# Token mixer followed by a routed expert layer and final normalisation

A Trainium2 kernel in raw Bass, and a series of changes to it. Each change is traced through the code, then its result is given.

The expert part runs eight pairs of experts, and each pair takes 24 weight loads through an eight-slot `ring` filled by the sync engine. For every load the scalar engine rounds a high part and raises `hi_done`, the vector engine subtracts it for a low part and raises `lo_done`, and the tensor engine multiplies and raises `eaten`; the two `split` functions run four loads ahead. Gate and up products build in `pa[0]` and `pa[1]`, and down products in `p45`. `p67` serves both the transposed hidden rows and the `combine` results, which the vector engine adds into `acc` while the next pair, if there is one, is under way. Each of these four engines walks the same 24 steps in its own program order, and semaphore counts that grow with the pair index `i` order the engines against each other.

## The inputs

The reference program's inputs, by name, type and shape:

~~~text
x_prompt: float32 [1, 128, 1024]
x_sample: float32 [1, 512, 1024]
state_lru: float32 [1, 1, 2, 512]
state_hgrn: float32 [1, 1, 2, 4, 128, 128]
c: float32 [1, 1024]
c_ctx: float32 [1024]
w_ada: float32 [1, 1024, 6144]
b_ada: float32 [1, 6144]
norm_mix: float32 [1, 1024]
w_in: float32 [1, 1024, 3584]
conv_w: float32 [1, 4, 512]
conv_b: float32 [1, 512]
lru_wa: float32 [1, 2, 8, 64, 64]
lru_ba: float32 [1, 2, 512]
lru_wx: float32 [1, 2, 8, 64, 64]
lru_bx: float32 [1, 2, 512]
lru_lambda: float32 [1, 2, 512]
norm_lru: float32 [1, 512]
hgrn_gamma: float32 [2, 2, 512]
norm_hgrn: float32 [1, 128]
w_out: float32 [1, 1024, 1024]
norm_ffn: float32 [1, 1024]
w_router: float32 [1, 1024, 16]
w_gate: float32 [1, 16, 1024, 1024]
w_up: float32 [1, 16, 1024, 1024]
w_down: float32 [1, 16, 1024, 1024]
norm_final: float32 [1024]
~~~

## The kernel

This version passes the check below. Parts that the changes do not touch are left out, as marked.

~~~python
import numpy as np
import concourse.bass as bass
from concourse import mybir
from contextlib import ExitStack
F32 = mybir.dt.float32
F32R = mybir.dt.float32r
I32 = mybir.dt.int32
U32 = mybir.dt.uint32
ALU = mybir.AluOpType
ACT = mybir.ActivationFunctionType
AX = mybir.AxisListType
P = 128
D = 1024
KT = D // P
TS, TP = 512, 128
T = TS + TP
NT = T // P
GRID_W = 64
ROWS = TS // GRID_W
CONV_W, CONV_LEFT = 4, 2
LT = 4
HEADS = 4
DK = 128
NE = 16
CS, CP = 2 * TS // NE, 2 * TP // NE
CE = CS + CP
PAIRS = NE // 2
EPS = 1e-6
SLOTS = 8
LEAF = 16
LEVELS = (64, 32, 16)
QSCALE = float(DK) ** -0.5
GELU_C = 0.7978845608028654
ROWS_OF = dict(c=8, c_ctx=8, norm_mix=8, conv_w=16, conv_b=4, lru_ba=8, lru_bx=8, lru_lambda=8,
               norm_lru=4, hgrn_gamma=16, norm_hgrn=1, norm_ffn=8, state_lru=8)
ROW0, _at = {}, 0
for _name, _rows in ROWS_OF.items():
    ROW0[_name] = _at
    _at += _rows
N_PARAM = _at
N_MODT = 6 * KT
PAIR_LOADS = [(e, kind, half, kq) for e, kind, half in
              ((0, "g", 0), (0, "u", 0), (0, "g", 1), (0, "u", 1), (1, "g", 0), (1, "u", 0),
               (1, "g", 1), (1, "u", 1), (0, "d", 0), (0, "d", 1), (1, "d", 0), (1, "d", 1))
              for kq in range(2)]
NL = len(PAIR_LOADS)
KQ = KT // 2
ROWS_E = (CE, P)
AT_S = (0, CS)
AT_P = (CS, 0)
AHEAD_M, AHEAD_E = 2, 4
COMBINE_AT = 3
IN_Q, IN_FF, IN_FB, IN_V, IN_OG = 2, 3, 4, 5, 6
def plan():
    def ada(c):
        return [("ada", c, kq) for kq in range(2)]
    s = sum((ada(c) for c in range(4)), []) + [("mods", 0)]
    s += [("xT", k) for k in range(KT)]
    s += [("xr", j) for j in range(LT)] + [("gr", j) for j in range(LT)]
    head0 = [("in", 0, g) for g in (IN_Q, IN_OG, IN_FF, IN_FB, IN_V)]
    for j in range(LT):
        s += ada(4 + 2 * j) + ada(5 + 2 * j)
        s += [("gate", j, d, g) for d in range(2) for g in range(2)]
        s += [("lru", j)]
    s += [("mods", 1), ("lru_sq",)] + head0[:2] + [("lru_norm",)] + head0[2:]
    later = {h: [("in", h, g) for g in (IN_Q, IN_OG, IN_FF, IN_FB, IN_V)] for h in range(1, HEADS)}
    later[HEADS] = []
    for h in range(HEADS):
        todo = later[h + 1]
        for d in range(2):
            mine, todo = todo[:3], todo[3:]
            for step in range(4):
                s += [("prep", h, d, step)]
                if step < len(mine):
                    s += [mine[step]]
            s += [("scores", h, d), ("out", h, d)]
        s += [("head_sq", h), ("head_norm", h)]
    return s
STREAMED = ("ada", "xr", "gr", "in")
STAGES = plan()
LOADS = [x for x in STAGES if x[0] in STREAMED] + [("out", half, kq) for half in range(2) for kq in range(2)]
LOAD_AT = {what: n for n, what in enumerate(LOADS)}
N_PRE = len(LOADS)
N_SPLIT = N_PRE - 4
PLAN = [("split", 0)]
for _x in STAGES:
    if _x[0] in STREAMED and LOAD_AT[_x] + 1 < N_SPLIT:
        PLAN.append(("split", LOAD_AT[_x] + 1))
    PLAN.append(_x)
RINGED = ("xT", "xr", "gr", "gate", "lru_norm", "in", "head_norm")
USE = {what: n for n, what in enumerate([x for x in PLAN if x[0] in RINGED])}
N_USE = len(USE)
FULL_AT = {what: n for n, what in enumerate([x for x in PLAN if x[0] in RINGED and x[0] not in STREAMED])}
N_FULL = len(FULL_AT)
def program(nc, x_prompt, x_sample, state_lru, state_hgrn, c, c_ctx, w_ada, b_ada, norm_mix, w_in,
# ... lines 96 to 98 left out
    h_rows = nc.dram_tensor("h_rows", [T, D], F32).ap()
    ctx = ExitStack()
    with ctx:
        ctx.enter_context(nc.allow_non_contiguous_dma(reason="small per-head and per-block tiles"))
        def sb(name, shape, dt=F32):
            return ctx.enter_context(nc.sbuf_tensor(name, shape, dt))
        def sem(name):
            return ctx.enter_context(nc.semaphore(name))
        with nc.sbuf_tensor("ring", [P, SLOTS, 2048], F32) as ring:
# ... lines 108 to 121 left out
        csr = sb("csr", [P, KT, 4], F32R)
        sp = sb("sp", [P, 6, 8])
        lb = sb("lb", [P, 8])
        oml = sb("oml", [P, 8])
        dgam = sb("dgam", [P, 8])
        lru_last = sb("lru_last", [P, 2, LT])
        lru_last_r = sb("lru_last_r", [8, P])
        decay = sb("decay", [P, NT])
        stat = sb("stat", [P, 4, NT])
        w_rt = sb("w_rt", [P, KT, NE])
        sm = sb("sm", [P, 2, 4])
        aff = sb("aff", [P, 2, NE])
        slot_s = sb("slot_s", [P, 2, 8])
        slot_p = sb("slot_p", [32, 8])
        slot_q = sb("slot_q", [CE, 2, 8])
        row_s = sb("row_s", [P, PAIRS + 1], I32)
        row_p = sb("row_p", [32, PAIRS + 1], I32)
        now_s = sb("now_s", [P, 1], I32)
        now_p = sb("now_p", [32, 1], I32)
        def phase(*parts):
            with ExitStack() as over:
                got = [over.enter_context(nc.sbuf_tensor(name or f"skip{n}", [P, size], dt))
                       for n, (name, size, dt) in enumerate(parts)]
            return [g for g, (name, _, _) in zip(got, parts) if name]
        hi_m, hTh, hTl, yT_, reg_c, reg_d, reg_e = phase(
            ("hi_m", AHEAD_M * 2048, F32R), ("hTh", KT * T, F32R), ("hTl", KT * T, F32R),
            ("yT", KT * T, F32), ("reg_c", 6400, F32), ("reg_d", 5120, F32), ("reg_e", 2048, F32))
        (acc_,) = phase((None, 9216, F32), ("acc", NT * D, F32))
        (hi_e, g2b, xsTh, xsTl, hTah, hTal, sel_s_, g2a, xg_s_, xg_p_, hid0, hid1, outv, sel_p_,
         out_h, out_l, outp_h, outp_l, hTbh, hTbl) = phase(
            ("hi_e", AHEAD_E * 2048, F32R), ("g2b", D, F32), (None, NT * D, F32),
            ("xsTh", KT * (CE + P), F32R), ("xsTl", KT * (CE + P), F32R), ("hidAh", KT * CE, F32R), ("hidAl", KT * CE, F32R),
            ("sel_s", TS, F32R), ("g2a", D, F32), ("xg_s", D, F32), ("xg_p", D, F32), ("hid0", D, F32), ("hid1", D, F32),
            ("outv", D, F32), ("sel_p", P, F32R), (None, 128, F32),
            ("out_h", D, F32R), ("out_l", D, F32R), ("outp_h", D, F32R), ("outp_l", D, F32R), (None, D, F32),
            ("hidBh", D, F32R), ("hidBl", D, F32R))
# ... lines 158 to 166 left out
        XP = ROWS * (GRID_W + 3) + TP + 3
# ... lines 168 to 174 left out
        W = [reg_c[:, (3 + m) * T:(4 + m) * T] for m in range(7)]
# ... lines 176 to 192 left out
        idxf_p = reg_e[0:NE, 896:944]
        g2r = [g2a, g2b]
        xsT = [[t[:, 0:KT * CE].rearrange("p (k n) -> p k n", k=KT),
                t[:, KT * CE:].rearrange("p (k n) -> p k n", k=KT)] for t in (xsTh, xsTl)]
# ... lines 197 to 202 left out
        def f(ap):
            return ap.bitcast(F32)
        def wm(n, part):
            a = (n % AHEAD_M) * 2048
            return ring_lo[:, n % SLOTS, :] if part else hi_m[:, a:a + 2048]
        def we(j, part):
            a = (j % AHEAD_E) * 2048
            return ring_lo[:, (N_PRE + j) % SLOTS, :] if part else hi_e[:, a:a + 2048]
        def ps(name):
            return ctx.enter_context(nc.psum_tensor(name, [P, 1024], F32))
        pa = [ps("pa0"), ps("pa1")]
        p45, p67 = ps("p45"), ps("p67")
        s_par, s_x, s_wbd, s_consts = sem("params_loaded"), sem("x_loaded"), sem("gate_weights_loaded"), sem("consts_made")
        s_zero, pads_zero = sem("gate_weights_zeroed"), sem("conv_padding_zeroed")
# ... lines 217 to 269 left out
        def col(name, i=0):
            return pv[:, ROW0[name] + i:ROW0[name] + i + 1]
        def cols(name, a=0, b=None):
            n = ROWS_OF[name] if b is None else b
            return pv[:, ROW0[name] + a:ROW0[name] + n]
        def flat(ap):
            names = "abcdef"[:len(ap.shape)]
            return ap.rearrange(f"{' '.join(names)} -> ({' '.join(names)})") if len(names) > 1 else ap
# ... lines 278 to 280 left out
        def seq(ap, d):
            if d == 0:
                return [(slice(0, T), ap[:, 0:T])]
            return [(slice(0, TS), ap[:, 0:TS][:, ::-1]), (slice(TS, T), ap[:, TS:T][:, ::-1])]
        block = ctx.enter_context(nc.Block())
        @block.sync
        def _(sp_eng):
# ... lines 288 to 301 left out
            def pair(i):
                for j, (e, kind, half, kq) in enumerate(PAIR_LOADS):
                    n = N_PRE + j
                    if isinstance(i, int) and j < SLOTS:
                        if n - SLOTS < N_SPLIT:
                            sp_eng.wait_ge(eaten, n - SLOTS + 1)
                        else:
                            sp_eng.wait_ge(wo_used, n - SLOTS - N_SPLIT + 1)
                    else:
                        sp_eng.wait_ge(eaten, i * NL + N_SPLIT + j - SLOTS + 1)
                    wsrc = {"g": w_gate, "u": w_up, "d": w_down}[kind][0]
                    src = wsrc[bass.ds(i * 2 + e, 1), kq * 512:(kq + 1) * 512, half * 512:(half + 1) * 512]
                    sp_eng.dma_start(ring[:, n % SLOTS, :].rearrange("p (k n) -> p k n", k=KQ),
                                     src.rearrange("o (k p) n -> p (o k) n", p=P)).then_inc(loaded[n % SLOTS], 16)
            pair(0)
            with sp_eng.Fori(1, PAIRS) as i:
                pair(i)
            for i in range(NT):
# ... lines 320 to 324 left out
        def _(pool):
# ... lines 326 to 365 left out
            def gather():
                pool.indirect_dma_start(xg_s, None, h_rows, bass.IndirectOffsetOnAxis(now_s[:, :], 0)).then_inc(g_s, 16)
                pool.indirect_dma_start(xg_p, None, h_rows, bass.IndirectOffsetOnAxis(now_p[:, :], 0)).then_inc(g_p, 16)
            gather()
            with pool.Fori(0, PAIRS - 1) as i:
# ... lines 371 to 373 left out
                gather()
            pool.wait_ge(g_s, 16 * PAIRS)
            pool.wait_ge(g_p, 16 * PAIRS)
            pool.wait_ge(st_dma, 16 * (1 + 2 * HEADS))
        @block.tensor
        def _(pe):
            def mm(out, lhsT, rhs, start=True, stop=True, **kw):
                return nc.tensor.matmul(out, lhsT, rhs, start=start, stop=stop, **kw)
            def wait_pa(n):
                if n >= 2:
                    pe.wait_ge(empty[n % 2], n // 2)
            def three(out, stat, mov, first, last):
                mm(out, stat[0], mov[0], first, False)
                mm(out, stat[0], mov[1], False, False)
                return mm(out, stat[1], mov[0], False, last)
            def project(item):
                n, ld = USE[item], LOAD_AT[item]
                pe.wait_ge(lo_done, ld + 1)
                wait_pa(n)
                for k in range(KT):
                    w = [wm(ld, part)[:, k * P:(k + 1) * P] for part in range(2)]
                    for a, b in ((0, TS), (TS, T)):
                        r = three(pa[n % 2][:, a:b], w, [hT[0][:, k, a:b], hT[1][:, k, a:b]], k == 0, k == KT - 1)
                r.then_inc(eaten, 1)
# ... lines 398 to 402 left out
            for item in PLAN:
                kind = item[0]
                if kind == "ada":
# ... lines 406 to 410 left out
                    for k in range(KQ):
                        for part in range(2):
                            r = mm(p67[0:4, 0:512], csr[:, kq * KQ + k, :], wm(ld, part)[:, k * 512:(k + 1) * 512],
                                   kq == 0 and k == 0 and part == 0, kq == 1 and k == KQ - 1 and part == 1)
                    r.then_inc(eaten, 1)
                    if kq == 1:
                        pe.wait_ge(adr_done, ch + 1)
                        for m in range(4):
                            mt = 4 * ch + m
                            r = nc.tensor.transpose(p45[:, 4 * mt:4 * mt + 4], ada_row[:, m * P:(m + 1) * P], ident[0:4, 0:4])
                        r.then_inc(ada_ps, 1)
                elif kind == "xT":
# ... lines 423 to 455 left out
                elif kind == "scores":
# ... lines 457 to 460 left out
                    if u == 0:
                        pe.wait_ge(lst_done, 1)
                        pe.wait_ge(mods_done, 2)
                    if d == 0 and h >= 1:
                        pe.wait_ge(hy, h)
                    for n in range(NT):
                        r = nc.tensor.transpose(p67[:, n * P:(n + 1) * P], vT[:, n * P:(n + 1) * P], ident[:, :])
                    r.then_inc(vt_ps, 1)
                    for n in range(NT):
                        if n >= 2:
                            pe.wait_ge(sc_done, NT * u + n - 1)
                        elif u >= 1:
                            pe.wait_ge(o_done, u)
                        dst = p45[:, 512 * (n % 2):512 * (n % 2) + P]
                        at = n * P
                        mm(dst, W[4][:, at:at + P], W[3][:, at:at + P])
# ... lines 477 to 489 left out
                elif kind == "out":
# ... lines 491 to 495 left out
                    for n in range(NT):
                        a = n * P
                        mm(p45[:, a:a + P], v_tok[:, a:a + P], scT[:, a:a + P], True, n == NT - 1)
                        if n < NT - 1:
                            st = s0[u % 2] if n == 0 else s123[n - 1]
                            mm(p45[:, a:a + P], st, W[5][:, a:a + P], False, True)
                    r = mm(p45[:, 4 * P:5 * P], v_tok[:, 4 * P:5 * P], scT[:, 4 * P:5 * P])
                    r.then_inc(o_ps, 1)
                elif kind == "head_norm":
# ... lines 505 to 518 left out
            def y_tile(i):
                m = N_USE + 6 + i
                wait_pa(m)
                if i == 0:
                    pe.wait_ge(hy, HEADS)
                for half in range(2):
                    for k in range(KT):
                        ld = LOAD_AT[("out", half, k // KQ)]
                        if i == 0 and k % KQ == 0:
                            pe.wait_ge(loaded[ld % SLOTS], 16 * (ld // SLOTS + 1))
                        r = mm(pa[m % 2][:, half * 512:half * 512 + 512], yT[:, k, i * P:(i + 1) * P],
                               ring[:, ld % SLOTS, (k % KQ) * 512:(k % KQ + 1) * 512], k == 0, k == KT - 1)
                        if i == NT - 1 and k % KQ == KQ - 1 and (half, k) != (1, KT - 1):
                            r.then_inc(wo_used, 1)
                r.then_inc(full, 1)
# ... lines 534 to 536 left out
            def h_turn(i):
                pe.wait_ge(h_ready, i + 1)
                if i == 0:
                    pe.wait_ge(o_done, 2 * HEADS)
                if i >= 1:
                    pe.wait_ge(ht_done, i)
                for k in range(KT):
                    r = nc.tensor.transpose(p45[:, k * P:(k + 1) * P], h_tok[i % 2][:, k * P:(k + 1) * P], ident[:, :])
                r.then_inc(ht_ps, 1)
            def route(i):
                pe.wait_ge(ht_done, i + 1)
                if i >= 1:
                    pe.wait_ge(at_done, i)
                for k in range(KT):
                    r = mm(p67[:, 0:NE], h2T[i % 2][:, k * P:(k + 1) * P], w_rt[:, k, :], k == 0, k == KT - 1)
                r.then_inc(lg_ps, 1)
                pe.wait_ge(aff_done, i + 1)
                nc.tensor.transpose(p67[0:NE, 512:512 + P], aff[:, i % 2, :], ident[:, :]).then_inc(at_ps, 1)
# ... lines 555 to 568 left out
            for m, src in enumerate((idxf_s, val_s)):
                for odd in range(2):
                    mm(p45[64 * odd:64 * odd + 64, 8 * m:8 * m + 8], src, ident[0:NE, odd:NE:2])
            mm(p45[0:32, 16:24], idxf_p[:, 16:48], ident[0:NE, 0:NE:2], True, False)
            mm(p45[0:32, 16:24], idxf_p[:, 0:32], ident[0:NE, 1:NE:2], False, True)
            for m, src in enumerate((idxf_p, val_p)):
                for e in range(2):
                    r = mm(p45[AT_P[e]:AT_P[e] + CP, 24 + 8 * m:32 + 8 * m], src[:, 16:32], ident[0:NE, e:NE:2])
            r.then_inc(slots_ps, 1)
            def turn_rows(i, first):
                pe.wait_ge(g_s, 16 * (i + 1))
                pe.wait_ge(g_p, 16 * (i + 1))
                for k in range(KT):
                    r = nc.tensor.transpose(pa[0][:, k * P:(k + 1) * P], xg_s[:, k * P:(k + 1) * P], ident[:, :])
                r.then_inc(xs_ps, 1)
                for k in range(KT):
                    r = nc.tensor.transpose(pa[1][:, k * 32:(k + 1) * 32], xg_p[:, k * P:(k + 1) * P], ident[0:32, 0:32])
                r.then_inc(xs_ps, 1)
                pe.wait_ge(xs_ps, i * 2 + 2)
                pe.sem_inc(xg_used, 1)
# ... lines 589 to 592 left out
            def load(i, j):
                e, kind, half, kq = PAIR_LOADS[j]
                pe.wait_ge(lo_done, i * NL + N_SPLIT + j + 1)
                hcols = slice(half * 512, half * 512 + 512)
                out = (p45 if kind == "d" else pa["gu".index(kind)])[0:ROWS_E[e], hcols]
                for k in range(KQ):
                    kk_ = kq * KQ + k
                    st = [(hidT[e][part] if kind == "d" else xsT[part][e])[:, kk_, 0:ROWS_E[e]] for part in range(2)]
                    r = three(out, st, [we(j, part)[:, k * 512:(k + 1) * 512] for part in range(2)],
                              kk_ == 0, kk_ == KT - 1)
                r.then_inc(eaten, 1)
            def turn_hidden(e):
                n = ROWS_E[e]
                for k in range(KT):
                    r = nc.tensor.transpose(p67[:, k * P:k * P + n], hid[e][:, k * P:(k + 1) * P], ident[0:n, 0:n])
                r.then_inc(ht2_ps, 1)
            def combine(i, t):
                if t == 0:
                    pe.wait_ge(sel_done, i + 1)
                    pe.wait_ge(out_done, i * 4 + 4)
                else:
                    pe.wait_ge(cb_done, i * NT + t)
                for half in range(2):
                    sl = sel_s[:, t * P:(t + 1) * P] if t < NT - 1 else sel_p
                    for part in range(2):
                        ro = (out_s if t < NT - 1 else out_p)[part][:, half * 512:half * 512 + 512]
                        r = mm(p67[:, half * 512:half * 512 + 512], sl, ro, part == 0, part == 1)
                r.then_inc(cb_ps, 1)
            def pair(i, first, last):
                pe.wait_ge(xs_done, i * 2 + 2)
                for j in range(NL):
                    if j == 8:
                        pe.wait_ge(hid_done, i * 4 + 1)
                    if j == 10:
                        pe.wait_ge(hid_done, i * 4 + 2)
                        if not first:
                            pe.wait_ge(cb_done, i * NT)
                        turn_hidden(0)
                    if j == 16:
                        pe.wait_ge(ht2_done, i * 2 + 1)
                    if j == 18:
                        pe.wait_ge(hid_done, i * 4 + 4)
                        turn_hidden(1)
                    if j == 19 and not last:
                        turn_rows(i + 1, False)
                    if j == 20:
                        pe.wait_ge(ht2_done, i * 2 + 2)
                        pe.wait_ge(ov_done, i * 4 + 1)
                    if j == 22:
                        pe.wait_ge(ov_done, i * 4 + 2)
                    load(i, j)
                    if not first and COMBINE_AT <= j < COMBINE_AT + NT:
                        combine(i - 1, j - COMBINE_AT)
            pair(0, True, False)
            with pe.Fori(1, PAIRS - 1) as i:
                pair(i, False, False)
            pair(PAIRS - 1, False, True)
            pe.wait_ge(ht2_done, PAIRS * 2)
            for t in range(NT):
                combine(PAIRS - 1, t)
        @block.scalar
        def _(act):
            steps = [0]
            def chain(ins):
                steps[0] += 1
                ins.then_inc(act_step, 1)
                act.wait_ge(act_step, steps[0])
            def A(out, in_, f, **kw):
                return nc.scalar.activation(out, in_, f, **kw)
# ... lines 662 to 682 left out
            def pa_of(item):
                n = USE[item]
                if item[0] in STREAMED:
                    act.wait_ge(eaten, LOAD_AT[item] + 1)
                else:
                    act.wait_ge(full, FULL_AT[item] + 1)
                return pa[n % 2], empty[n % 2]
# ... lines 690 to 832 left out
            def squares(i):
                act.wait_ge(acc_done, i + 1)
                A(h_tok[i % 2], acc[:, i, :], ACT.Square, accum_out=stat[:, 0, i:i + 1]).then_inc(ss2, 1)
                act.wait_ge(h_sc, i + 1)
                A(stat[:, 2, i:i + 1], stat[:, 1, i:i + 1], ACT.Sqrt).then_inc(h_std, 1)
            def turn_out(i):
                act.wait_ge(h_ready, i + 1)
                dst = h_rows[i * P:(i + 1) * P, :]
                act.dma_start(dst, h_tok[i % 2]).then_inc(h_store[i % 2], 16)
                act.wait_ge(ht_ps, i + 1)
                if i >= 2:
                    act.wait_ge(lg_ps, i - 1)
                A(h2T[i % 2], p45[:, :], ACT.Copy).then_inc(ht_done, 1)
            def softmax_exp(i):
                act.wait_ge(mx_done, i + 1)
                A(aff[:, i % 2, :], p67[:, 0:NE], ACT.Exp, bias=sm[:, i % 2, 0:1],
                  accum_out=sm[:, i % 2, 1:2]).then_inc(ex_done, 1)
# ... lines 850 to 855 left out
            for g in range(2):
# ... lines 857 to 860 left out
                top, bottom = (0, 1) if g == 0 else (1, 0)
                A(g2r[top][0:CS, :], pa[m % 2][0:CS, :], ACT.Copy)
                A(g2r[bottom][CS:P, :], pa[m % 2][CS:P, :], ACT.Copy).then_inc(empty[m % 2], 1)
                act.wait_ge(empty[m % 2], m // 2 + 1)
            act.sem_inc(g2_done, 1)
            def split(i, j):
                n = N_PRE + j
                act.wait_ge(loaded[n % SLOTS], i * (NL // SLOTS * 16) + 16 * (n // SLOTS + 1))
                act.wait_ge(eaten, i * NL + N_SPLIT + j - AHEAD_E + 1)
                A(we(j, 0), ring[:, n % SLOTS, :], ACT.Copy).then_inc(hi_done, 1)
            def silu(i, m):
                e, half = m // 2, m % 2
                act.wait_ge(eaten, i * NL + N_SPLIT + 4 * m + 4)
                hc = slice(half * 512, half * 512 + 512)
                A(hid[e][:, hc], pa[0][0:ROWS_E[e], hc], ACT.Silu).then_inc(silu_done, 1)
            def hidden_high(i, e):
                act.wait_ge(ht2_ps, i * 2 + e + 1)
                n = ROWS_E[e]
                A(hidT[e][0][:, :, 0:n], p67[:, :].rearrange("p (k n) -> p k n", k=KT)[:, :, 0:n],
                  ACT.Copy).then_inc(hth_done, 1)
            def rows_high(i):
                act.wait_ge(xs_ps, i * 2 + 1)
                src = pa[0][:, :].rearrange("p (k e n) -> p k e n", k=KT, e=2)
                for e in range(2):
                    r = A(xsT[0][e][:, :, AT_S[e]:AT_S[e] + CS], src[:, :, e, :], ACT.Copy)
                r.then_inc(xsh_done, 1)
                act.wait_ge(xs_ps, i * 2 + 2)
                src = pa[1][:, 0:KT * 32].rearrange("p (k e n) -> p k e n", k=KT, e=2)
                for e in range(2):
                    r = A(xsT[0][e][:, :, AT_P[e]:AT_P[e] + CP], src[:, :, e, :], ACT.Copy)
                r.then_inc(xsh_done, 1)
            def out_high(i, m):
                e, half = m // 2, m % 2
                act.wait_ge(ov_done, i * 4 + m + 1)
                hc = slice(half * 512, half * 512 + 512)
                rs = slice(AT_S[e], AT_S[e] + CS)
                A(out_s[0][rs, hc], outv[rs, hc], ACT.Copy)
                rs = slice(AT_P[e], AT_P[e] + CP)
                A(out_p[0][rs, hc], outv[rs, hc], ACT.Copy).then_inc(oh_done, 1)
            act.wait_ge(x0_done, 1)
            rows_high(0)
            for j in range(AHEAD_E):
                split(0, j)
            def pair(i, first, last):
                for j in range(NL):
                    if j in (3, 7, 11, 15):
                        silu(i, j // 4)
                    if j == 10:
                        hidden_high(i, 0)
                    if j == 18:
                        hidden_high(i, 1)
                    if j in (17, 19, 21):
                        out_high(i, (j - 17) // 2)
                    if not first and j == 0:
                        out_high(i - 1, 3)
                    if j == 19 and not last:
                        rows_high(i + 1)
                    if j + AHEAD_E < NL:
                        split(i, j + AHEAD_E)
                    elif not last:
                        split(i + 1, j + AHEAD_E - NL)
            pair(0, True, False)
            with act.Fori(1, PAIRS - 1) as i:
                pair(i, False, False)
            pair(PAIRS - 1, False, True)
            out_high(PAIRS - 1, 3)
            for i in range(NT):
                act.wait_ge(cb_done, NT * (PAIRS - 1) + i + 1)
                if i >= 2:
                    act.wait_ge(f_ss, i - 1)
# ... lines 931 to 934 left out
        def _(dve):
            steps = [0]
            def chain(ins):
                steps[0] += 1
                ins.then_inc(dve_step, 1)
                dve.wait_ge(dve_step, steps[0])
            V = nc.vector
# ... lines 942 to 978 left out
            def state_tensor(j, d):
                return col("state_lru", 4 * d + j)
            for item in PLAN:
# ... lines 982 to 1000 left out
                elif kind == "mods":
                    a, b = ((0, 2 * KT), (2 * KT, N_MODT))[item[1]]
                    dve.wait_ge(ada_ps, (4, 12)[item[1]])
                    src = p45[:, 4 * a:4 * b].rearrange("p (m g) -> p m g", g=4)
                    chain(V.tensor_tensor(mods[:, a:b, :], src[:, :, 0:2], bv[:, a:b].unsqueeze(2).to_broadcast([P, b - a, 2]),
                                          ALU.add))
# ... lines 1007 to 1080 left out
                    def weigh(dst, src, s):
                        return V.scalar_tensor_tensor(dst, src, s, dst, ALU.mult, ALU.mult)
# ... lines 1083 to 1117 left out
                elif kind == "scores":
                    u = 2 * item[1] + item[2]
                    for n in range(NT):
                        dve.wait_ge(sc_ps, NT * u + n + 1)
                        V.copy_predicated(scT[:, n * P:(n + 1) * P], causal[:, :],
                                          p45[:, 512 * (n % 2):512 * (n % 2) + P]).then_inc(sc_done, 1)
                    dve.wait_ge(u_ps, u + 1)
                    dve.wait_ge(s0_in[u % 2], 16 * (u // 2 + 1))
# ... lines 1126 to 1133 left out
                elif kind == "out":
# ... lines 1135 to 1137 left out
                    if d == 0:
                        if h >= 1:
                            dve.wait_ge(hy, h)
                        V.tensor_copy(o_sum[:, :], p45[:, 0:T]).then_inc(o_done, 1)
                    else:
                        dve.wait_ge(o_done, u)
                        V.tensor_tensor(o_sum[:, 0:TS], o_sum[:, 0:TS], p45[:, 0:TS][:, ::-1], ALU.add)
                        V.tensor_tensor(o_sum[:, TS:T], o_sum[:, TS:T], p45[:, TS:T][:, ::-1], ALU.add).then_inc(o_done, 1)
                elif kind == "head_norm":
                    n, h = USE[item], item[1]
# ... lines 1148 to 1175 left out
            def softmax(i):
                dve.wait_ge(lg_ps, i + 1)
                if i >= 2:
                    dve.wait_ge(at_ps, i - 1)
                chain(V.reduce_max(sm[:, i % 2, 2:3], p67[:, 0:NE], AX.X))
                V.tensor_scalar(sm[:, i % 2, 0:1], sm[:, i % 2, 2:3], -1.0, None, ALU.mult).then_inc(mx_done, 1)
                dve.wait_ge(ex_done, i + 1)
                chain(V.reciprocal(sm[:, i % 2, 3:4], sm[:, i % 2, 1:2]))
                V.tensor_scalar(aff[:, i % 2, :], aff[:, i % 2, :], sm[:, i % 2, 3:4], None, ALU.mult).then_inc(aff_done, 1)
                dve.wait_ge(at_ps, i + 1)
                V.tensor_copy(affT[:, i * P:(i + 1) * P], p67[0:NE, 512:512 + P]).then_inc(at_done, 1)
# ... lines 1187 to 1192 left out
            for g in range(4):
                V.memset((val_p[:, 0:16], val_p[:, 32:48], idxf_p[:, 0:16], idxf_p[:, 32:48])[g], 0.0)
            for a, b, val, idx, vo, count in ((0, TS, val_s, idx_s, 0, CS), (TS, T, val_p, idx_p, 16, CP)):
                row = affT[:, a:b]
                for n in range(0, count, 8):
# ... lines 1198 to 1203 left out
            V.tensor_scalar(idxf_p[:, 16:32], idxf_p[:, 16:32], float(TS), None, ALU.add).then_inc(topk_done, 1)
            chain(V.memset(row_s[:, :], 0))
            chain(V.memset(row_p[:, :], 0))
            chain(V.memset(slot_q[:, :, :], -1.0))
            dve.wait_ge(full, N_FULL + 6 + NT)
            for part in range(2):
                V.memset(f(xsT[part][1]), 0.0)
                r = V.memset(f(out_p[part]), 0.0)
            r.then_inc(x0_done, 1)
            dve.wait_ge(slots_ps, 1)
            chain(V.tensor_copy(slot_s[:, :, :].rearrange("p a b -> p (a b)"), p45[:, 0:16]))
            chain(V.tensor_copy(slot_p[:, :], p45[0:32, 16:24]))
            for e in range(2):
                rs = slice(AT_P[e], AT_P[e] + CP)
                chain(V.tensor_copy(slot_q[rs, :, :].rearrange("p a b -> p (a b)"), p45[rs, 24:40]))
            chain(V.tensor_copy(row_s[:, 0:PAIRS], slot_s[:, 0, :]))
            chain(V.tensor_copy(row_p[:, 0:PAIRS], slot_p[:, :]))
            V.tensor_copy(now_s[:, :], row_s[:, 0:1])
            V.tensor_copy(now_p[:, :], row_p[:, 0:1]).then_inc(slots_done, 1)
            dve.wait_ge(iota_done, 1)
            dve.wait_ge(x0_done, 1)
            dve.wait_ge(g2_done, 1)
            def split(i, j):
                n = N_PRE + j
                dve.wait_ge(hi_done, i * NL + N_SPLIT + j + 1)
                V.tensor_tensor(we(j, 1), ring[:, n % SLOTS, :], f(we(j, 0)), ALU.subtract).then_inc(lo_done, 1)
            def rows_low(i):
                for m, (buf, size, at, count) in enumerate(((pa[0], KT * P, AT_S, CS), (pa[1], KT * 32, AT_P, CP))):
                    dve.wait_ge(xsh_done, i * 2 + m + 1)
                    src = buf[:, 0:size].rearrange("p (k e n) -> p k e n", k=KT, e=2)
                    for e in range(2):
                        c_ = slice(at[e], at[e] + count)
                        r = V.tensor_tensor(xsT[1][e][:, :, c_], src[:, :, e, :], f(xsT[0][e][:, :, c_]), ALU.subtract)
                    r.then_inc(xs_done, 1)
            def hidden(i, m):
                e, half = m // 2, m % 2
                dve.wait_ge(silu_done, i * 4 + m + 1)
                hc = slice(half * 512, half * 512 + 512)
                V.tensor_tensor(hid[e][:, hc], hid[e][:, hc], pa[1][0:ROWS_E[e], hc], ALU.mult).then_inc(hid_done, 1)
            def hidden_low(i, e):
                dve.wait_ge(hth_done, i * 2 + e + 1)
                n = ROWS_E[e]
                V.tensor_tensor(hidT[e][1][:, :, 0:n], p67[:, :].rearrange("p (k n) -> p k n", k=KT)[:, :, 0:n],
                                f(hidT[e][0][:, :, 0:n]), ALU.subtract).then_inc(ht2_done, 1)
            def scaled(i, m):
                e, half = m // 2, m % 2
                dve.wait_ge(eaten, i * NL + N_SPLIT + 2 * m + 18)
                hc, rs = slice(half * 512, half * 512 + 512), slice(AT_S[e], AT_S[e] + CS)
                if not isinstance(i, int) or i > 0 or m > 1:
                    dve.wait_ge(out_done, i * 4 + m - 1)
                V.scalar_tensor_tensor(outv[rs, hc], p45[rs, hc], slot_s[rs, 1, bass.ds(i, 1)], g2r[e][rs, hc],
                                       ALU.mult, ALU.mult)
                rs = slice(AT_P[e], AT_P[e] + CP)
                V.scalar_tensor_tensor(outv[rs, hc], p45[rs, hc], slot_q[rs, 1, bass.ds(i, 1)], g2r[e][rs, hc],
                                       ALU.mult, ALU.mult).then_inc(ov_done, 1)
            def out_low(i, m):
                e, half = m // 2, m % 2
                dve.wait_ge(oh_done, i * 4 + m + 1)
                hc, rs = slice(half * 512, half * 512 + 512), slice(AT_S[e], AT_S[e] + CS)
                V.tensor_tensor(out_s[1][rs, hc], outv[rs, hc], f(out_s[0][rs, hc]), ALU.subtract)
                rs = slice(AT_P[e], AT_P[e] + CP)
                V.tensor_tensor(out_p[1][rs, hc], outv[rs, hc], f(out_p[0][rs, hc]), ALU.subtract).then_inc(out_done, 1)
            def next_index(i):
                V.tensor_copy(now_s[:, :], row_s[:, bass.ds(i + 1, 1)])
                V.tensor_copy(now_p[:, :], row_p[:, bass.ds(i + 1, 1)]).then_inc(now_done, 1)
            def select(i):
                V.tensor_scalar(sel_s, iota_t[:, 0:TS], slot_s[:, 0, bass.ds(i, 1)], None, ALU.is_equal)
                V.tensor_scalar(sel_p, iota_t[0:CE, TS:T], slot_q[:, 0, bass.ds(i, 1)], None,
                                ALU.is_equal).then_inc(sel_done, 1)
            def add(i, t):
                dve.wait_ge(cb_ps, i * NT + t + 1)
                V.tensor_tensor(acc[:, t, :], acc[:, t, :], p67[:, :], ALU.add).then_inc(cb_done, 1)
            rows_low(0)
            for j in range(AHEAD_E):
                split(0, j)
            def pair(i, first, last):
                for j in range(NL):
                    if not first and j == 0:
                        scaled(i - 1, 3)
                    if j == 0 and not last:
                        dve.wait_ge(g_s, i * 16 + 16)
                        dve.wait_ge(g_p, i * 16 + 16)
                        next_index(i)
                    if j in (3, 7, 11, 15):
                        hidden(i, j // 4)
                    if j == 10:
                        hidden_low(i, 0)
                    if j == 18:
                        hidden_low(i, 1)
                    if j in (17, 19, 21):
                        scaled(i, (j - 17) // 2)
                    if j == 20 and not last:
                        rows_low(i + 1)
                    if j in (18, 20, 22):
                        out_low(i, (j - 18) // 2)
                    if j + AHEAD_E < NL:
                        split(i, j + AHEAD_E)
                    elif not last:
                        split(i + 1, j + AHEAD_E - NL)
                    if not first and j == 1:
                        out_low(i - 1, 3)
                    if not first and COMBINE_AT <= j < COMBINE_AT + NT:
                        add(i - 1, j - COMBINE_AT)
                    if j == COMBINE_AT + NT:
                        select(i)
            pair(0, True, False)
            with dve.Fori(1, PAIRS - 1) as i:
                pair(i, False, False)
            pair(PAIRS - 1, False, True)
            scaled(PAIRS - 1, 3)
            out_low(PAIRS - 1, 3)
            for t in range(NT):
                add(PAIRS - 1, t)
            dve.wait_ge(f_ss, NT)
            V.tensor_scalar(stat[:, 1, :], stat[:, 0, :], 1.0 / D, EPS, ALU.mult, ALU.add).then_inc(f_var, 1)
            dve.wait_ge(f_std, 1)
            chain(V.reciprocal(stat[:, 3, :], stat[:, 2, :]))
            dve.wait_ge(nf_in, 16)
            for i in range(NT):
                V.scalar_tensor_tensor(acc[:, i, :], acc[:, i, :], stat[:, 3, i:i + 1], nf_row, ALU.mult,
                                       ALU.mult).then_inc(f_y, 1)
_INS = ["x_prompt", "x_sample", "state_lru", "state_hgrn", "c", "c_ctx", "w_ada", "b_ada", "norm_mix", "w_in",
        "conv_w", "conv_b", "lru_wa", "lru_ba", "lru_wx", "lru_bx", "lru_lambda", "norm_lru", "hgrn_gamma",
        "norm_hgrn", "w_out", "norm_ffn", "w_router", "w_gate", "w_up", "w_down", "norm_final"]
_OUTS = [(1, TP, D), (1, TS, D), (1, 1, 2, LT * P), (1, 1, 2, HEADS, DK, DK)]
def kernel(**inputs):
# ... lines 1330 to 1335 left out
    for name in _INS:
        a = _np.ascontiguousarray(inputs[name])
        arrays[f"in_{name}_dram"] = a
        args.append(nc.dram_tensor(f"in_{name}_dram", a.shape, _mybir.dt.from_np(a.dtype), kind="ExternalInput").ap())
    for i, shape in enumerate(_OUTS):
        args.append(nc.dram_tensor(f"out_{i}_dram", shape, _mybir.dt.float32, kind="ExternalOutput").ap())
# ... lines 1342 to 1345 left out
~~~

## The check

Each version is built for the chip and then run in the instruction-level simulator with its race detector on. The run must end, and the outputs must be finite and agree with the reference within bounds. A version can fail by a data race (a PSUM bank conflict among them), a semaphore race, a deadlock, NaN or inf, wrong values, a read of memory that it has not written, or a refusal by the build. The simulator fills memory that was never written with NaN and refuses most reads of bytes that still belong to an earlier tile.

## Change 1, to the kernel above

~~~diff
--- before.py
+++ after.py
@@ -623,7 +623,7 @@
                 for j in range(NL):
                     if j == 8:
                         pe.wait_ge(hid_done, i * 4 + 1)
-                    if j == 10:
+                    if j == 14:
                         pe.wait_ge(hid_done, i * 4 + 2)
                         if not first:
                             pe.wait_ge(cb_done, i * NT)
~~~

The change moves the tensor engine's wait on `hid_done` for `i * 4 + 2`, its `cb_done` wait and `turn_hidden(0)` from load 10 to load 14, leaving the other engines as they are. Two things are to be checked: whether loads 10 to 13 get their `lo_done` counts while `hidden_high` and `hidden_low` wait at step 10, and whether load 12 overwrites `pa[0]` only after `silu(i, 1)` has read it.

Loads 10 to 13 wait for `lo_done` of `i * NL + N_SPLIT` plus 11 to 14. Both `split` loops run four ahead, so step 9 issues `split(i, 13)`, and its scalar half needs the `eaten` count of load 9 and a `loaded` count whose transfer waits for load 5. `hidden_high` and `hidden_low` come at step 10 and hold back `split(i, 14)` and what follows it. The four loads proceed. Before load 14, `hid_done` has `i * 4 + 2` from step 7 and `cb_done` has `i * NT` from steps 3 to 7, so `turn_hidden(0)` raises `ht2_ps` and frees step 10.

`silu(i, 1)` reads columns 512 to 1023 of `pa[0]`, which load 12 writes. At vector step 7 `hidden(i, 1)` waits for `silu_done` of `i * 4 + 2`, and `split(i, 12)` stands at step 8 of the same queue, strict FIFO by the PSUM page of the Trainium skill. Load 12 waits for that split's `lo_done`, so the read is over. Load 14, writing the same columns of `pa[1]`, follows the moved `hid_done` wait.

Verdict: it passes the check.

Result: the version passed the check.

## Change 2, on top of change 1

~~~diff
--- before.py
+++ after.py
@@ -49,7 +49,7 @@
 AT_S = (0, CS)
 AT_P = (CS, 0)
 AHEAD_M, AHEAD_E = 2, 4
-COMBINE_AT = 3
+COMBINE_AT = (5, 7, 9, 11, 13)
 IN_Q, IN_FF, IN_FB, IN_V, IN_OG = 2, 3, 4, 5, 6
 def plan():
     def ada(c):
@@ -134,6 +134,7 @@
         slot_s = sb("slot_s", [P, 2, 8])
         slot_p = sb("slot_p", [32, 8])
         slot_q = sb("slot_q", [CE, 2, 8])
+        gates = sb("gates", [P, 2, PAIRS])
         row_s = sb("row_s", [P, PAIRS + 1], I32)
         row_p = sb("row_p", [32, PAIRS + 1], I32)
         now_s = sb("now_s", [P, 1], I32)
@@ -641,8 +642,8 @@
                     if j == 22:
                         pe.wait_ge(ov_done, i * 4 + 2)
                     load(i, j)
-                    if not first and COMBINE_AT <= j < COMBINE_AT + NT:
-                        combine(i - 1, j - COMBINE_AT)
+                    if not first and j in COMBINE_AT:
+                        combine(i - 1, COMBINE_AT.index(j))
             pair(0, True, False)
             with pe.Fori(1, PAIRS - 1) as i:
                 pair(i, False, False)
@@ -905,7 +906,7 @@
                 for j in range(NL):
                     if j in (3, 7, 11, 15):
                         silu(i, j // 4)
-                    if j == 10:
+                    if j == 14:
                         hidden_high(i, 0)
                     if j == 18:
                         hidden_high(i, 1)
@@ -1216,6 +1217,10 @@
             for e in range(2):
                 rs = slice(AT_P[e], AT_P[e] + CP)
                 chain(V.tensor_copy(slot_q[rs, :, :].rearrange("p a b -> p (a b)"), p45[rs, 24:40]))
+            chain(V.memset(gates[:, :, :], 0.0))
+            for e in range(2):
+                for slots, rs in ((slot_s, slice(AT_S[e], AT_S[e] + CS)), (slot_q, slice(AT_P[e], AT_P[e] + CP))):
+                    chain(V.tensor_copy(gates[rs, e, :], slots[rs, 1, :]))
             chain(V.tensor_copy(row_s[:, 0:PAIRS], slot_s[:, 0, :]))
             chain(V.tensor_copy(row_p[:, 0:PAIRS], slot_p[:, :]))
             V.tensor_copy(now_s[:, :], row_s[:, 0:1])
@@ -1286,7 +1291,7 @@
                         next_index(i)
                     if j in (3, 7, 11, 15):
                         hidden(i, j // 4)
-                    if j == 10:
+                    if j == 14:
                         hidden_low(i, 0)
                     if j == 18:
                         hidden_low(i, 1)
@@ -1302,9 +1307,9 @@
                         split(i + 1, j + AHEAD_E - NL)
                     if not first and j == 1:
                         out_low(i - 1, 3)
-                    if not first and COMBINE_AT <= j < COMBINE_AT + NT:
-                        add(i - 1, j - COMBINE_AT)
-                    if j == COMBINE_AT + NT:
+                    if not first and j in COMBINE_AT:
+                        add(i - 1, COMBINE_AT.index(j))
+                    if j == COMBINE_AT[-1] + 1:
                         select(i)
             pair(0, True, False)
             with dve.Fori(1, PAIRS - 1) as i:
~~~

The change spreads `combine` and `add` over steps 5 to 13, moves `hidden_high(i, 0)`, `hidden_low(i, 0)` and `select` to step 14, and fills a new buffer `gates` that nothing reads yet. Two things are to be checked: whether each `combine` result in `p67` is added before `p67` is overwritten, and whether `sel_s` and `sel_p` keep the previous pair's selection through the last `combine`.

`combine(i - 1, t)` follows load 5 + 2t, and `add(i - 1, t)` ends vector step 5 + 2t. For t from 1 to 4 the combine waits for `cb_done` of `(i - 1) * NT + t`, raised by add t - 1. That add stands behind `split(i, 7 + 2t)`, whose `eaten` count comes from load 3 + 2t, already issued. Ahead of combine 0, the `ht2_done` wait at load 20 covered the last read of `p67`. `turn_hidden(0)` at load 14 waits for `i * NT`, all five adds; `hidden_high(i, 0)` and `hidden_low(i, 0)` then wait at step 14 with splits through 17 done.

`select(i)` writes `sel_s` and `sel_p` at step 14, behind `add(i - 1, 4)` of step 13. That add waits for `cb_ps` of `i * NT`, raised by the last matmul of `combine(i - 1, 4)`. The TensorE page of the Trainium skill states that matmuls end in program order, so every read of the old selection is over. `combine(i, 0)` waits for `sel_done` of `i + 1`.

Verdict: it passes the check.

Result: the version passed the check.

## Change 3, on top of change 2

~~~diff
--- before.py
+++ after.py
@@ -624,7 +624,7 @@
                 for j in range(NL):
                     if j == 8:
                         pe.wait_ge(hid_done, i * 4 + 1)
-                    if j == 14:
+                    if j == 10:
                         pe.wait_ge(hid_done, i * 4 + 2)
                         if not first:
                             pe.wait_ge(cb_done, i * NT)
@@ -1253,13 +1253,10 @@
             def scaled(i, m):
                 e, half = m // 2, m % 2
                 dve.wait_ge(eaten, i * NL + N_SPLIT + 2 * m + 18)
-                hc, rs = slice(half * 512, half * 512 + 512), slice(AT_S[e], AT_S[e] + CS)
+                hc, rs = slice(half * 512, half * 512 + 512), slice(0, ROWS_E[e])
                 if not isinstance(i, int) or i > 0 or m > 1:
                     dve.wait_ge(out_done, i * 4 + m - 1)
-                V.scalar_tensor_tensor(outv[rs, hc], p45[rs, hc], slot_s[rs, 1, bass.ds(i, 1)], g2r[e][rs, hc],
-                                       ALU.mult, ALU.mult)
-                rs = slice(AT_P[e], AT_P[e] + CP)
-                V.scalar_tensor_tensor(outv[rs, hc], p45[rs, hc], slot_q[rs, 1, bass.ds(i, 1)], g2r[e][rs, hc],
+                V.scalar_tensor_tensor(outv[rs, hc], p45[rs, hc], gates[rs, e, bass.ds(i, 1)], g2r[e][rs, hc],
                                        ALU.mult, ALU.mult).then_inc(ov_done, 1)
             def out_low(i, m):
                 e, half = m // 2, m % 2
~~~

The change moves `turn_hidden(0)` and its waits on the tensor engine from load 14 to load 10, and makes `scaled` one product over `ROWS_E[e]` rows with `gates`. Two things are to be checked: whether `cb_done` can reach `i * NT` from the `combine` calls issued before load 10, and whether `p45`, `gates` and `g2r[e]` are written and finite in the added rows.

In pair 1, the first with `first` false, the tensor engine issues `combine(0, 0)`, `combine(0, 1)` and `combine(0, 2)` after loads 5, 7 and 9. Their adds at vector steps 5, 7 and 9 bring `cb_done` to 3. Before load 10 stands `pe.wait_ge(cb_done, i * NT)`, a wait for 5, while `combine(0, 3)` and `combine(0, 4)` follow loads 11 and 13, behind that wait in the same program. The count cannot pass 3.

The rows added in `scaled` are 16 to 63 of expert 1. `p45` has them from the 128-row "d" loads, `gates` from its memset and `g2r[1]` from the `g2r[top][0:CS, :]` copy, so this place holds.

The circle closes at step 10. The vector engine's `split(1, 14)` waits for `hi_done`. The scalar engine's `split(1, 14)`, which would raise it, waits for `eaten` of `NL + N_SPLIT + 11`, the increment of load 10. Load 10 sits behind the wait for `cb_done` of 5, which only the vector engine's later adds could supply. The kernel deadlocks in pair 1.

Verdict: it deadlocks.

Result: the version deadlocked.

~~~text
DeadlockException: Deadlock detected!
simulate(): machine quiescent with 23 timeline(s) still parked — deadlock:
  core 0 I-323: parked on SemWait { wait: SyncWait { sync_type: semaphore, id: 116, ant_name: Some("loads_used"), wait_mode: sem_ge_reg, wait_value: None, wait_reg: Some("SP_tmp_320") }, receive_overhead_ns: 0 }
  core 0 I-3748: parked on DeviceAcquire { device: Engine { engine: PE, component: WAIT_STAGE }, role: OTHER, parts: DeviceParts { mask: 65535, mode: 0 } }
  core 0 I-3748: parked on SemWait { wait: SyncWait { sync_type: semaphore, id: 222, ant_name: Some("combine_added"), wait_mode: sem_ge_reg, wait_value: None, wait_reg: Some("PE_tmp_3745") }, receive_overhead_ns: 29 }
  core 0 I-3749: parked on DeviceAcquire { device: Engine { engine: PE, component: WAIT_STAGE }, role: OTHER, parts: DeviceParts { mask: 65535, mode: 0 } }
[cut]
~~~
